# A change to a kernel

A Trainium2 kernel in raw Bass. Each change is traced through the code before it is run; then its result is given, and at the end why.

## The inputs

From the reference program:

~~~python
D_MODEL = 1024
BATCH = 1
SEQ = 256
DEPTH = 1
DEC_BATCH = 1
DEC_SEQ = 2048
PAST_LEN = 128
GRID_W = 64
EPS = 1e-6
N_HEADS = 8
N_KV_HEADS = 2
HEAD_DIM = 64
D_ATTN = N_HEADS * HEAD_DIM
D_KV = N_KV_HEADS * HEAD_DIM
Q_BLOCK = 128
ROPE_THETA = 10000.0
SSM_HEADS = 8
SSM_HEAD_DIM = 64
D_SSM = SSM_HEADS * SSM_HEAD_DIM
SSM_STATE = 64
SSM_GROUPS = 2
CONV_K = 5
CHUNK = 128
D_XBC = D_SSM + 2 * SSM_GROUPS * SSM_STATE
D_MIX = D_ATTN + D_SSM
D_IN_PROJ = D_ATTN + 2 * D_KV + D_SSM + D_XBC + 2 * SSM_HEADS
N_EGROUPS = 4
EXPERTS_PER_GROUP = 8
N_EXPERTS = N_EGROUPS * EXPERTS_PER_GROUP
TOP_K = 2
D_EXPERT = 512
MOE_BLOCK = 128
N_MOD = 6
kernel_name = "hymba_axial_gqa_bissd_hmoe_encoder"
~~~

The reference program's inputs, by name, type and shape:

~~~text
x_prompt: float32 [1, 256, 1024]
x_sample: float32 [1, 2048, 1024]
c_prompt: float32 [1, 1024]
c_sample: float32 [1, 1024]
w_ada: float32 [1, 1024, 6144]
b_ada: float32 [1, 6144]
norm1_g: float32 [1, 1024]
w_in: float32 [1, 1024, 2064]
q_norm_g: float32 [1, 64]
k_norm_g: float32 [1, 64]
attn_out_g: float32 [1, 512]
conv_w: float32 [1, 5, 1, 768]
conv_b: float32 [1, 768]
a_log: float32 [1, 2, 8]
dt_bias: float32 [1, 2, 8]
d_skip: float32 [1, 8]
ssm_norm_g: float32 [1, 512]
w_out: float32 [1, 1024, 1024]
norm2_g: float32 [1, 1024]
w_rg: float32 [1, 1024, 4]
b_rg: float32 [1, 4]
w_re: float32 [1, 4, 1024, 8]
b_re: float32 [1, 4, 8]
w1: float32 [1, 32, 1024, 512]
w3: float32 [1, 32, 1024, 512]
w2: float32 [1, 32, 512, 1024]
final_g: float32 [1024]
~~~

## The kernel

This version passes the check below. Parts that the changes do not touch are left out, as marked.

~~~python
import math
from contextlib import ExitStack
import numpy as np
import concourse.bass as bass
from concourse import mybir
F32 = mybir.dt.float32
I32 = mybir.dt.int32
F32R = mybir.dt.float32r
ALU = mybir.AluOpType
ACT = mybir.ActivationFunctionType
AX = mybir.AxisListType
P = 128
D = 1024
KC = D // P
# ... lines 15 to 18 left out
ST = 256
NST = T // ST
HD = 64
NH, NKV = 8, 2
NQK = NH + NKV
GRID_W = 64
THETA = 10000.0
SSM_H, SSM_G, SSM_N = 8, 2, 64
D_SSM = 512
D_XBC = D_SSM + 2 * SSM_G * SSM_N
XC = D_XBC // P
TAPS = 5
# ... lines 31 to 36 stand in the diff
NE = NG * EG
# ... lines 38 to 44 stand in the diff
def wait_alone(eng, sem, value, passed):
    if isinstance(value, int):
        wait(eng, sem, value)
    else:
        eng.wait_ge(sem, value)
        eng.sem_inc(passed, 1)
class Tally:
    def __init__(self, eng, sem):
        self.eng, self.sem, self.base, self.n = eng, sem, 0, 0
    def done(self, instruction):
        instruction.then_inc(self.sem, 1)
        self.n += 1
    def link(self, instruction):
        self.done(instruction)
        self.eng.wait_ge(self.sem, self.base + self.n)
    def here(self):
        return self.base + self.n
    def at(self, base):
# ... lines 63 to 68 stand in the diff
        def sb(name, shape, dt=F32):
            return ctx.enter_context(nc.sbuf_tensor(name, shape, dt))
# ... lines 71 to 92 stand in the diff
            for src in ("c_prompt", "c_sample", "norm1_g", "norm2_g", "conv_w", "conv_b", "attn_out_g", "ssm_norm_g"):
                n = math.prod(I[src].shape) // P
                flat = I[src]
# ... lines 96 to 98 left out
                sp.dma_start(rows[at:at + n, :], flat.rearrange("(r p) -> r p", p=P)).then_inc(rows_in, 16)
# ... lines 100 to 114 stand in the diff
            gp.memset(S["empty_slots"][:, :, 0], 0).then_inc(zeroed, 1)
            gp.memset(S["empty_slots"][:, :, 1], 2 * T).then_inc(zeroed, 1)
            gp.wait_ge(zeroed, 3)
            gp.memset(S["kT1"][HD:HD + 1, :, :].bitcast(F32), 1.0).then_inc(zeroed, 1)
            gp.wait_ge(zeroed, 4)
            gp.dma_start(R["row_ids"].rearrange("(p b) o -> p b o", p=P), S["empty_slots"][:, :, :]).then_inc(zero_out, 16)
# ... lines 121 to 173 stand in the diff
        for u in range(2):
# ... lines 175 to 177 left out
def input_phase(nc, I, S, R):
    ctx = ExitStack()
    with ctx:
        def sb(name, shape, dt=F32):
# ... lines 182 to 191 stand in the diff
        qr = sb("qk_rotated", [P, 2, NQK * HD])
        hst = sb("head_stat", [P, 2, 3, NQK])
        rope = sb("rope_tables", [P, S_SAMPLE // P, 2, HD // 2])
        gain = sb("qk_gain", [P, NQK, HD])
# ... lines 196 to 201 left out
        ps_x = ctx.enter_context(nc.psum_tensor("ps_x", [P, KC, P], F32))
        ps_q = ctx.enter_context(nc.psum_tensor("ps_qT", [P, NH, P], F32))
# ... lines 204 to 213 stand in the diff
        q_turned, k_turned, q_staged, k_kept = sem("q_turned"), sem("k_turned"), sem("q_staged"), sem("k_kept")
        conv_ready, tail_ready = sem("conv_ready"), sem("tail_ready")
        act_own, dve_own = sem("act_own"), sem("dve_own")
        block = ctx.enter_context(nc.Block())
        conv_rows = R["conv"].rearrange("(c p) t -> p c t", p=P)
# ... lines 219 to 230 stand in the diff
                sp.dma_start(gain[:, h0:h0 + n, :], src).then_inc(consts_in, 16)
# ... lines 232 to 238 stand in the diff
                    sp.dma_start(R["z"][rows, :], zs[:, j, :]).then_inc(z_out[j], 16)
                    wait_alone(sp, q_staged, s * 2 + j + 1, S["passed"])
                    sp.dma_start(R["qT"][:, :, rows], qTs[:, :, :]).then_inc(q_out, 16)
# ... lines 242 to 257 left out
            gp.memset(tail[:, :, :], 0.0).then_inc(pool_zero, 1)
# ... lines 259 to 265 stand in the diff
                own.link(act.activation(xhat[:, j, :], x[:, j, :], ACT.Square, accum_out=stat[:, j, 0:1]))
                own.link(act.activation(stat[:, j, 1:2], stat[:, j, 0:1], ACT.Ln, scale=1.0 / D, bias=S["eps"][:, :]))
                own.link(act.activation(stat[:, j, 2:3], stat[:, j, 1:2], ACT.Exp, scale=-0.5))
                act.activation(xhat[:, j, :], x[:, j, :], ACT.Identity, scale=stat[:, j, 2:3]).then_inc(xhat_ready, 1)
# ... lines 270 to 280 left out
            def head_rms(s, j):
                act.wait_ge(var_ready, s * 2 + j + 1)
                own.link(act.activation(hst[:, j, 1, :], hst[:, j, 0, :], ACT.Ln, scale=1.0 / HD, bias=S["eps"][:, :]))
                act.activation(hst[:, j, 2, :], hst[:, j, 1, :], ACT.Exp, scale=-0.5).then_inc(rms_ready, 1)
            def take_z(s, j):
# ... lines 286 to 296 stand in the diff
                    head_rms(s, j)
                    take_z(s, j)
                    if not (isinstance(s, int) and s == NST - 1):
# ... lines 300 to 308 left out
        def _(pe):
            w = S["w_in"]
            def turn_x(s, j):
                pe.wait_ge(xhat_ready, s * 2 + j + 1)
                wait(pe, n1_ready, s * 2 + j)
                for k in range(KC):
                    last = nc.tensor.transpose(ps_x[:, k, :], xhat[:, j, k * P:(k + 1) * P], S["ident"][:, :])
                last.then_inc(x_turned, 1)
            def project(p, j, r, parts):
                at = 0
                for c0, n in parts:
                    for k in range(KC):
                        last = nc.tensor.matmul(ps_o[:, r, at:at + n], n1T[:, p, k, j * P:(j + 1) * P], w[:, k, c0:c0 + n],
                                                start=(k == 0), stop=(k == KC - 1))
                    at += n
                last.then_inc(proj[r], 1)
            def project_xbc(s, p, r):
                for c in range(2):
                    c0 = C_XBC + (2 * r + c) * P
# ... lines 328 to 331 left out
            def turn_qk(s, j):
                wait_alone(pe, qr_ready, s * 2 + j + 1, S["passed"])
                wait_alone(pe, q_staged, s * 2 + j, S["passed"])
                for h in range(NH):
                    last = nc.tensor.transpose(ps_q[0:HD, h, :], qr[:, j, h * HD:(h + 1) * HD], S["ident"][:, :])
                last.then_inc(q_turned, 1)
                wait_alone(pe, k_kept, s * 2 + j, S["passed"])
# ... lines 339 to 358 stand in the diff
                pe.wait_ge(k_taken, s * 2 + 2)
# ... lines 360 to 366 left out
        def _(dve):
            own = Tally(dve, dve_own)
            split = Tally(dve, kq_own)
            PROLOGUE, FIRST, STEP = 1, 17, 13
# ... lines 371 to 378 stand in the diff
# ... lines 379 to 391 left out
                parts = [rot[:, n, :].rearrange("p (h a d) -> p h a d", h=NQK, a=2) for n in range(4)]
# ... lines 393 to 398 left out
            def keep_qk(s, j):
# ... lines 400 to 404 left out
                cols = bass.ds(s * ST + j * P, P)
# ... lines 406 to 423 left out
# ... lines 424 to 431 stand in the diff
                split.at(s * 4)
# ... lines 433 to 451 left out
def query_tiles(eng, n):
    for t in range(2 if n > 2 else 0):
        yield t, t
    if n > 4:
        with eng.Fori(1, n // 2 - 1) as i:
            for u in range(2):
# ... lines 458 to 464 stand in the diff
    GQ = NH // NKV
    W = GQ * P
    PART = min(512, KT * P)
    H = KT * P // PART
# ... lines 469 to 475 stand in the diff
    AFTER_LAST = range(NS, NS + D_OUT)
    ctx = ExitStack()
    with ctx:
        def sb(name, shape, dt=F32):
            return ctx.enter_context(nc.sbuf_tensor(f"{name}_{g}", shape, dt))
        def sem(name):
            return ctx.enter_context(nc.semaphore(f"{name}_{g}"))
# ... lines 483 to 485 left out
# ... lines 486 to 492 stand in the diff
# ... lines 493 to 495 left out
        ps_m = ctx.enter_context(nc.psum_tensor(f"ps_max_{g}", [P, 2, 512], F32))
        ps_s = ctx.enter_context(nc.psum_tensor(f"ps_scores_{g}", [P, 2, 1024], F32))
# ... lines 498 to 500 left out
        scores, exp_done, pv_done, acc_done = (sem(n) for n in ("scores", "exp_done", "pv_done", "acc_done"))
# ... lines 502 to 518 left out
        def _(sp):
            def load(dst, t, hi, done):
                rows = slice(0, HD) if hi else slice(HD, P)
# ... lines 522 to 529 left out
# ... lines 530 to 535 stand in the diff
                    load_q(t + 1, 1 - p)
                if not (isinstance(t, int) and t >= NQ - 2):
# ... lines 538 to 543 left out
            sp.wait_ge(o_taken, NQ * NKV)
# ... lines 545 to 550 stand in the diff
            def maximum(t, p, n):
                h, part = divmod(n, H)
# ... lines 553 to 556 left out
                k0 = first * P + part * PART
# ... lines 558 to 562 left out
                    last = nc.tensor.matmul(ps_m[HD:HD + 1, h // 4, (h % 4) * P:(h % 4 + 1) * P], nm[:, p, h:h + 1], S["ident"][:, :],
                                            start=(h % 4 == 0), stop=(h % 4 == 3), skip_group_check=True)
# ... lines 565 to 604 left out
            for t, p in query_tiles(pe, NQ):
                for n in range(NS):
# ... lines 607 to 611 left out
                    if n == ROW_STEP and not is_last(t):
# ... lines 613 to 618 stand in the diff
                act.wait_ge(row_ready, t + 1)
                act.activation(ql[HD:HD + 1, p, :, :], ps_m[HD:HD + 1, :, :].rearrange("p b (h n) -> p (b h) n", n=P), ACT.Copy).then_inc(q_ready, 1)
# ... lines 621 to 643 left out
        def _(dve):
# ... lines 645 to 680 left out
            nc.vector.tensor_tensor(fold[:, :], S["ident"][:, 0:HD], S["ident"][:, HD:P], ALU.add).then_inc(fold_ready, 1)
            for n in range(NM):
                maximum(0, 0, n)
            for t, p in query_tiles(dve, NQ):
                for n in range(NS):
# ... lines 686 to 688 left out
# ... lines 689 to 694 stand in the diff
def ssm_phase(nc, I, S, R):
    ctx = ExitStack()
    H, N2, W = SSM_H, 2 * SSM_H, D_SSM
    GW = W // SSM_G
    HG = SSM_H // SSM_G
    ACS, EA, DT, DTDE, CD = range(5)
    with ctx:
        def sb(name, shape, dt=F32):
            return ctx.enter_context(nc.sbuf_tensor(name, shape, dt))
        def sem(name):
            return ctx.enter_context(nc.semaphore(name))
        xb = S["x_and_B"][:, :].rearrange("p (c t) -> p c t", c=XC - 1)
        cT, stats, stb, y, masks = S["cT"], S["stats"], S["back_states"], S["y"], S["masks"]
        bias = sb("dt_bias_row", [P, N2])
# ... lines 709 to 731 left out
        xs_ready, sacs_ready, sm_ready, turned, xt_ready, cbm_ready, cbd_ready = (sem(n) for n in ("xs_ready", "sacs_ready", "sm_ready", "turned", "xt_ready", "cbm_ready", "cbd_ready"))
# ... lines 733 to 762 left out
                nc.gpsimd.tensor_tensor(sacs[:, :, :], S["ident"][:, :].rearrange("p (o n) -> p o n", o=1).to_broadcast([P, N2, P]),
                                        stats[:, bass.ds(c, 1), ACS, :].rearrange("p o h -> p (o h)").rearrange("p (h o) -> p h o", o=1).to_broadcast([P, N2, P]),
                                        ALU.mult).then_inc(sacs_ready, 1)
# ... lines 766 to 851 left out
                    nc.tensor.transpose(b_x[:, n * P:(n + 1) * P], xs[:, p, n, :], S["ident"][:, :])
                wait(pe, cbm_ready, c)
                nc.tensor.transpose(b_c[:, 0:P], xs[:, p, 4, :], S["ident"][:, :])
# ... lines 855 to 944 left out
            def weights(c, p, d):
                dve.wait_ge(cbm_ready, c + 1)
                dve.wait_ge(e_ready, c * 2 + d + 1)
                v4 = e[:, p, d].rearrange("p (g k) n -> p g k n", g=SSM_G)
                m4 = cbm[:, p, d].rearrange("p g (o n) -> p g o n", o=1).to_broadcast([P, SSM_G, HG, P])
                nc.vector.tensor_tensor(v4, v4, m4, ALU.mult).then_inc(g_ready, 1)
# ... lines 951 to 991 left out
    ctx = ExitStack()
    H, W = SSM_H, D_SSM
    GW, HG = W // SSM_G, SSM_H // SSM_G
    EA, CD = 1, 4
    SLOTS, PARTS = 4, 3
    with ctx:
        def sb(name, shape, dt=F32):
            return ctx.enter_context(nc.sbuf_tensor(name, shape, dt))
        def sem(name):
            return ctx.enter_context(nc.semaphore(name))
# ... lines 1002 to 1092 left out
    ctx = ExitStack()
    with ctx:
        def sb(name, shape, dt=F32):
            return ctx.enter_context(nc.sbuf_tensor(name, shape, dt))
        def sem(name):
            return ctx.enter_context(nc.semaphore(name))
# ... lines 1099 to 1115 left out
        ps_m = ctx.enter_context(nc.psum_tensor("ps_mixT", [P, KC, P], F32))
# ... lines 1117 to 1120 left out
        m_in, x_in, h_out, n2_out = ([sem(f"{n}{j}") for j in range(2)] for n in ("m_in", "res_in", "h_out", "n2_out"))
# ... lines 1122 to 1124 left out
        act_own, dve_own = sem("act_own_o"), sem("dve_own_o")
# ... lines 1126 to 1192 left out
                    last = nc.tensor.transpose(ps_m[:, k, :], m[:, p, k * P:(k + 1) * P], S["ident"][:, :])
# ... lines 1194 to 1198 left out
                    last = nc.tensor.transpose(ps_n[:, k, :], n2[:, p, k * P:(k + 1) * P], S["ident"][:, :])
                last.then_inc(n_turned, 1)
            def project(t, p):
                pe.wait_ge(mT_ready, t + 1)
                wait(pe, o_taken, t)
                for n in range(2):
                    for k in range(KC):
                        last = nc.tensor.matmul(ps_o[:, n * 512:(n + 1) * 512], mT[:, p, k, :], w[:, k, n * 512:(n + 1) * 512],
                                                start=(k == 0), stop=(k == KC - 1))
                last.then_inc(o_ready, 1)
# ... lines 1209 to 1278 left out
def load_weights(sp, I, S, e, j, names, done):
    for name in names:
        src = I[name][0, bass.ds(e, 1), :, :].rearrange("o (k p) n -> p (o k) n", p=P)
        n = D if name == "w2" else DE
        dst = S["w2"][:, j, :] if name == "w2" else S["w13"][:, j, ("w1", "w3").index(name), :]
        sp.dma_start(dst.rearrange("p (k n) -> p k n", n=n), src).then_inc(done, 16)
def route_phase(nc, I, S, R):
# ... lines 1286 to 1291 stand in the diff
        def sem(name):
            return ctx.enter_context(nc.semaphore(name))
# ... lines 1294 to 1309 left out
# ... lines 1310 to 1315 stand in the diff
            sem(n) for n in ("route_in", "route_chain", "route_act", "route_both", "route_counted", "slots_ready", "ids_ready", "tables_ready"))
        scattered = S["pool_dma"]["scattered"]
# ... lines 1318 to 1320 left out
        def _(sp):
# ... lines 1322 to 1332 stand in the diff
                gp.iota(ids[:, k, :, 0], [[P, NT]], base=0, channel_multiplier=1).then_inc(ids_ready, 1)
# ... lines 1334 to 1348 left out
        def _(pe):
            pe.wait_ge(loaded, 48)
            pe.wait_ge(both, 3)
            for n in range(2):
                part = big[:, 3, n * HT:(n + 1) * HT, :].rearrange("p c e -> p (c e)")
# ... lines 1354 to 1359 stand in the diff
            V = nc.vector
# ... lines 1361 to 1393 left out
            L(V.tensor_tensor(S["weights"][:, 1, :], S["weights"][:, 0, :], g1[:, 6, :], ALU.mult))
# ... lines 1395 to 1452 left out
# ... lines 1453 to 1458 stand in the diff
    MB = MAX_BLOCKS
    PIECES, RING, PW = 12, 3, 2048
    UP_END, DOWN_END = (3, 7), (9, 11)
    with ctx:
        def sb(name, shape, dt=F32):
            return ctx.enter_context(nc.sbuf_tensor(name, shape, dt))
        def sem(name):
            return ctx.enter_context(nc.semaphore(name))
# ... lines 1467 to 1481 left out
        ps_x = ctx.enter_context(nc.psum_tensor("ps_blockT", [P, KC // 2, P], F32))
# ... lines 1483 to 1486 left out
        xg_in, y_out = ([S["pool_dma"][f"{n}{j}"] for j in range(2)] for n in ("xg_in", "y_out"))
        idx_ready, didx_ready, yb_free = sem("idx_ready"), sem("didx_ready"), sem("yb_free")
        hi_done, lo_done, used, up_split, down_split = (sem(n) for n in ("w_hi_done", "w_lo_done", "w_used", "up_split", "down_split"))
        turned, xh_done, xl_done, sg_ready, h_ready, h_turned, hh_done, hl_done, y_taken = (
            sem(n) for n in ("block_turned", "xh_done", "xl_done", "sg_ready", "eh_ready", "h_turned", "hh_done", "hl_done", "y_taken"))
# ... lines 1492 to 1521 left out
# ... lines 1522 to 1529 stand in the diff
                gp.indirect_dma_start(xg[:, j, :], None, R["n2"], bass.IndirectOffsetOnAxis(ap=idx[:, j, 0:1], axis=0)).then_inc(xg_in[j], 16)
            def scatter(b, j, turn):
                nc.gpsimd.tensor_copy(didx[:, j, :].rearrange("p (a o) -> p a o", a=1), table[:, bass.ds(b, 1), :]).then_inc(didx_ready, 1)
# ... lines 1533 to 1537 left out
# ... lines 1538 to 1553 stand in the diff
            def turn(b, j, r, i):
                pe.wait_ge(xg_in[j], i * 16 + 16)
                wait(pe, xl_done, b * 2 + r)
                for k in range(KC // 2):
                    c0 = (r * KC // 2 + k) * P
                    last = nc.tensor.transpose(ps_x[:, k, :], xg[:, j, c0:c0 + P], S["ident"][:, :])
# ... lines 1560 to 1583 left out
                    last = nc.tensor.transpose(ps_h[:, c, :], hb[:, j, c * P:(c + 1) * P], S["ident"][:, :])
# ... lines 1585 to 1744 left out
    ctx = ExitStack()
    with ctx:
        def sb(name, shape, dt=F32):
            return ctx.enter_context(nc.sbuf_tensor(name, shape, dt))
        def sem(name):
            return ctx.enter_context(nc.semaphore(name))
# ... lines 1751 to 1761 left out
        ws_ready, a_ready, summed, gated, res_ready, st_ready, inv_ready, o_ready, act_own = (
            sem(n) for n in ("ws_ready", "a_ready", "summed", "gated", "res_ready", "st_ready_c", "inv_ready_c", "o_ready_c", "act_own_c"))
# ... lines 1764 to 1815 left out
            def weights(t, p, turn):
                wait(dve, summed, t - 2)
                dve_w = S["weights"][:, :, bass.ds(t, 1)].rearrange("p k o -> p (k o)")
                nc.vector.tensor_scalar(ws[:, p, :], dve_w, 1.0, None, ALU.mult).then_inc(ws_ready, 1)
# ... lines 1820 to 1839 left out
def clear_released(nc):
    numbers = sorted(nc.released_uncleared_semaphores)
    with nc.Block() as block:
        @block.gpsimd
        def _(gp):
            first = previous = numbers[0]
            for n in numbers[1:] + [None]:
                if n != previous + 1:
                    gp.sem_clear(range(first, previous + 1))
                    first = n
                previous = n if n is not None else previous
def program(nc, I, O):
    R = {name: nc.dram_tensor(f"scratch_{name}", shape, dt).ap() for name, shape, dt in (
        ("mod", (2, 6 * D), F32), ("qT", (P, NH, T), F32), ("z", (T, 512), F32), ("conv", (D_XBC, CONV_W), F32),
        ("mix", (T, D), F32), ("h", (T, D), F32), ("n2", (T, D), F32),
        ("y", (2 * T, D), F32), ("row_ids", (P * TABLE_BLOCKS, 2), I32))}
    S = {}
    keep = ExitStack()
    with keep:
        def sb(name, shape, dt=F32, stack=keep):
            S[name] = stack.enter_context(nc.sbuf_tensor(name, shape, dt))
        S["passed"] = keep.enter_context(nc.semaphore("passed"))
        S["pool_dma"] = {n: keep.enter_context(nc.semaphore(n)) for n in (
            "zero_out", "scattered", "xg_in0", "xg_in1", "y_out0", "y_out1")}
# ... lines 1864 to 1871 stand in the diff
        with mixer:
# ... lines 1873 to 1885 stand in the diff
            S["w_out"] = S["x_and_B"][:, 0:KC * D].rearrange("p (k n) -> p k n", k=KC)
            S["w_out_loaded"] = out.enter_context(nc.semaphore("w_out_loaded"))
# ... lines 1888 to 1897 left out
        sb("weights", [P, 2, NT])
# ... lines 1899 to 1932 left out
    I = {name: nc.dram_tensor(f"in_{name}", a.shape, mybir.dt.from_np(a.dtype), kind="ExternalInput").ap()
         for name, a in arrays.items()}
# ... lines 1935 to 1939 left out
~~~

## The check

Each version is built for the chip and then run in the instruction-level simulator with its race detector on. The run must end, and the outputs must be finite and agree with the reference within bounds. A version can fail by a data race, a semaphore race, a deadlock, NaN or inf, wrong values, a read of memory that it has not written, or a refusal by the build. The simulator fills memory that was never written with NaN and refuses most reads of bytes that still belong to an earlier tile.

## Change 1, to the kernel above

~~~diff
--- before.py
+++ after.py
@@ -31,6 +31,7 @@
 EPS = 1e-6
 C_Q, C_KV, C_Z, C_XBC, C_DT = 0, 512, 768, 1280, 2048
 D_PROJ = 2064
+W_IN_PARTS = ([(C_Q, 512)], [(C_KV, 256), (C_DT, 16)], [(C_Z, 512)], [(C_XBC, D_XBC)])
 CONV_BASE = (4, 268)
 CONV_W = CONV_BASE[1] + S_SAMPLE
 NG, EG = 4, 8
@@ -38,7 +39,9 @@
 DE = 512
 FC = DE // P
 MAX_BLOCKS = 2 * T // P + NE
-TABLE_BLOCKS = MAX_BLOCKS + 2
+MOD_FIRST, MOD_LAST, MOD_PART = 2 * D, 5 * D, 512
+MOD_SIDE = 3
+TABLE_BLOCKS = MAX_BLOCKS + 4
 def wait(eng, sem, value):
     if not (isinstance(value, int) and value <= 0):
         eng.wait_ge(sem, value)
@@ -63,6 +66,10 @@
         self.base, self.n = base, 0
 def rows_of(vector, n, length, offset=0):
     return bass.AP(tensor=vector.tensor, offset=offset, ap=[[0, n], [1, length]])
+def mod_cols(start, j):
+    return slice(start + j * MOD_PART, start + (j + 1) * MOD_PART)
+def side_rows(j):
+    return slice(j % MOD_SIDE * 32, j % MOD_SIDE * 32 + 2)
 def setup_phase(nc, I, S, R):
     ctx = ExitStack()
     with ctx:
@@ -71,22 +78,27 @@
         def sem(name):
             return ctx.enter_context(nc.semaphore(name))
         NV = 16 + 8 + 8 + TAPS * XC + XC + 4 + 4
+        HALF, SIDES = MOD_PART // 2, 2
         rows = sb("small_rows", [NV, P])
-        mrows = sb("mod_rows96", [96, P])
         sig = sb("c_sigmoid", [P, 16])
-        csilu = sb("c_silu", [P, 8, 2])
-        wada = sb("w_ada_tiles", [P, 3, KC, 512])
-        bada = sb("b_ada_rows", [2, 6 * D])
-        mrow = sb("mod_row", [2, 2, 512])
-        psum = ctx.enter_context(nc.psum_tensor("ps_setup", [P, 4, 512], F32))
+        csilu, x, xhat, stat, n1T = S["csilu"], S["x"], S["xhat"], S["norm_stat"], S["n1T"]
+        NJ = MOD_FIRST // MOD_PART
+        wada = sb("w_ada_tiles", [P, 3, KC, MOD_PART])
+        mod = sb("b_ada_and_mod", [P, NJ, HALF])
+        ps_c = ctx.enter_context(nc.psum_tensor("ps_cols", [P, 512], F32))
+        ps_m = ctx.enter_context(nc.psum_tensor("ps_mod", [P, 2, 512], F32))
+        ps_t = ctx.enter_context(nc.psum_tensor("ps_mod_cols", [P, 2 * KC, 2], F32))
+        ps_x = ctx.enter_context(nc.psum_tensor("ps_x_first", [P, 2, KC, P], F32))
         rows_in, w_in_sem = sem("rows_in"), [sem(f"wada_in{n}") for n in range(3)]
+        bada_in = sem("b_ada_in")
         cols_ready, cols_done, silu_ready = sem("cols_ready"), sem("cols_done"), sem("silu_ready")
         sig_ready = sem("sig_ready")
-        mod_ready, mod_done, mod_out = sem("mod_ready"), sem("mod_done"), [sem("mod_out0"), sem("mod_out1")]
-        mrows_in, mcols_ready, act_done = sem("mrows_in"), sem("mcols_ready"), sem("act_done")
-        zeroed, zero_out, dve_s = sem("zeroed"), S["pool_dma"]["zero_out"], sem("dve_setup")
-        NJ = 6 * D // 512
+        mod_ready, mod_done, mod_turned = sem("mod_ready"), sem("mod_done"), sem("mod_turned")
+        act_own, affine_ready = sem("act_setup"), sem("norm_affine_ready")
+        zeroed, zero_out = sem("zeroed"), S["pool_dma"]["zero_out"]
         block = ctx.enter_context(nc.Block())
+        def side(h):
+            return slice(h * 32, h * 32 + 2)
         @block.sync
         def _(sp):
             at = 0
@@ -100,15 +112,24 @@
                 at += n
             assert at == NV
             sp.dma_start(S["ident"][:, :], I["const_ident"]).then_inc(rows_in, 16)
-            sp.dma_start(bada[:, :], rows_of(I["b_ada"], 2, 6 * D)).then_inc(rows_in, 16)
             wv = I["w_ada"].rearrange("l (k p) n -> p (l k) n", p=P)
-            for j in range(NJ):
+            def load_ada(j):
                 if j >= 3:
                     sp.wait_ge(mod_ready, j - 2)
-                sp.dma_start(wada[:, j % 3], wv[:, :, j * 512:(j + 1) * 512]).then_inc(w_in_sem[j % 3], 16)
-                if j == 2:
-                    wi = I["w_in"].rearrange("l (k p) n -> p (l k) n", p=P)
-                    sp.dma_start(S["w_in"][:, :, :], wi).then_inc(S["w_in_loaded"], 16)
+                sp.dma_start(wada[:, j % 3], wv[:, :, mod_cols(0, j)]).then_inc(w_in_sem[j % 3], 16)
+            load_ada(0)
+            for h in range(SIDES):
+                src = bass.AP(tensor=I["b_ada"].tensor, offset=h * HALF, ap=[[0, 2], [MOD_PART, NJ], [1, HALF]])
+                sp.dma_start(mod[side(h), :, :], src).then_inc(bada_in, 16)
+            for j in range(2):
+                sp.dma_start(x[:, j, :], I["x_prompt"][0, j * P:(j + 1) * P, :]).then_inc(S["x_in"][j], 16)
+            for j in range(1, NJ):
+                load_ada(j)
+            wi = I["w_in"].rearrange("l (k p) n -> p (l k) n", p=P)
+            for n, parts in enumerate(W_IN_PARTS):
+                for c0, width in parts:
+                    sp.dma_start(S["w_in"][:, :, c0:c0 + width], wi[:, :, c0:c0 + width]).then_inc(S["w_in_loaded"][n], 16)
+            sp.dma_start(S["w_ada_ahead"][:, :, :], wv[:, 0:KC // 2, mod_cols(MOD_FIRST, 0)]).then_inc(S["ada_ahead_in"], 16)
         @block.gpsimd
         def _(gp):
             gp.memset(S["eps"][:, :], EPS).then_inc(zeroed, 1)
@@ -121,53 +142,74 @@
             gp.wait_ge(zero_out, 16)
         @block.tensor
         def _(pe):
-            pe.wait_ge(rows_in, 16 * 10)
-            nc.tensor.transpose(psum[:, 0, 0:NV], rows[:, :], S["ident"][0:NV, 0:NV]).then_inc(cols_ready, 1)
+            def turn_x(j):
+                pe.wait_ge(S["xhat_ready"], j + 1)
+                for k in range(KC):
+                    last = nc.tensor.transpose(ps_x[:, j, k, :], xhat[:, j, k * P:(k + 1) * P], S["ident"][:, :])
+                last.then_inc(S["x_turned"], 1)
+            def modulate(j):
+                pe.wait_ge(w_in_sem[j % 3], 16 * (j // 3 + 1))
+                wait(pe, mod_done, SIDES * (j - 1))
+                for k in range(KC):
+                    for h in range(SIDES):
+                        last = nc.tensor.matmul(ps_m[side(h), j % 2, 0:HALF], csilu[:, k, :], wada[:, j % 3, k, h * HALF:(h + 1) * HALF],
+                                                start=(k == 0), stop=(k == KC - 1))
+                last.then_inc(mod_ready, 1)
+            def turn_mod(j):
+                pe.wait_ge(mod_done, SIDES * (j + 1))
+                for r in range(MOD_PART // P):
+                    h, c = divmod(r, HALF // P)
+                    last = nc.tensor.transpose(ps_t[:, j * (MOD_PART // P) + r, :], mod[side(h), j, c * P:(c + 1) * P],
+                                               S["ident"][side(h), side(h)])
+                last.then_inc(mod_turned, 1)
+            pe.wait_ge(rows_in, 16 * 9)
+            nc.tensor.transpose(ps_c[:, 0:NV], rows[:, :], S["ident"][0:NV, 0:NV]).then_inc(cols_ready, 1)
             pe.wait_ge(silu_ready, 1)
             for j in range(NJ):
-                pe.wait_ge(w_in_sem[j % 3], 16 * (j // 3 + 1))
-                if j >= 2:
-                    pe.wait_ge(mod_done, j - 1)
-                for k in range(KC):
-                    last = nc.tensor.matmul(psum[0:2, 1 + j % 2, :], csilu[:, k, :], wada[:, j % 3, k, :],
-                                            start=(k == 0), stop=(k == KC - 1))
-                last.then_inc(mod_ready, 1)
-            pe.wait_ge(mrows_in, 16)
-            nc.tensor.transpose(psum[:, 3, 0:96], mrows[:, :], S["ident"][0:96, 0:96]).then_inc(mcols_ready, 1)
+                modulate(j)
+                if j > 0:
+                    turn_mod(j - 1)
+                if j >= NJ - 2:
+                    turn_x(j - (NJ - 2))
+            turn_mod(NJ - 1)
         @block.scalar
         def _(act):
+            own = Tally(act, act_own)
             act.wait_ge(cols_done, 1)
             act.activation(sig[:, :], S["cols"][:, 0:16], ACT.Sigmoid).then_inc(sig_ready, 1)
-            for j in range(NJ):
-                act.wait_ge(mod_done, j + 1)
-                act.dma_start(R["mod"][:, j * 512:(j + 1) * 512], mrow[:, j % 2, :]).then_inc(mod_out[j % 2], 16)
-            act.wait_ge(mod_out[0], 16 * (NJ // 2))
-            act.wait_ge(mod_out[1], 16 * (NJ // 2))
-            act.dma_start(mrows[:, :], R["mod"].rearrange("g (r p) -> (g r) p", p=P)).then_inc(mrows_in, 16)
+            act.wait_ge(zeroed, 1)
+            for j in range(2):
+                act.wait_ge(S["x_in"][j], 16)
+                own.link(act.activation(xhat[:, j, :], x[:, j, :], ACT.Square, accum_out=stat[:, j, 0:1]))
+                own.link(act.activation(stat[:, j, 1:2], stat[:, j, 0:1], ACT.Ln, scale=1.0 / D, bias=S["eps"][:, :]))
+                own.link(act.activation(stat[:, j, 2:3], stat[:, j, 1:2], ACT.Exp, scale=-0.5))
+                act.activation(xhat[:, j, :], x[:, j, :], ACT.Identity, scale=stat[:, j, 2:3]).then_inc(S["xhat_ready"], 1)
         @block.vector
         def _(dve):
-            own = Tally(dve, dve_s)
             dve.wait_ge(cols_ready, 1)
-            nc.vector.tensor_copy(S["cols"][:, :], psum[:, 0, 0:NV]).then_inc(cols_done, 1)
+            nc.vector.tensor_copy(S["cols"][:, :], ps_c[:, 0:NV]).then_inc(cols_done, 1)
             dve.wait_ge(cols_done, 1)
             dve.wait_ge(sig_ready, 1)
             nc.vector.tensor_tensor(csilu[:, :, :].rearrange("p k g -> p g k"),
                                     S["cols"][:, 0:16].rearrange("p (g k) -> p g k", g=2),
                                     sig[:, :].rearrange("p (g k) -> p g k", g=2), ALU.mult).then_inc(silu_ready, 1)
+            dve.wait_ge(bada_in, 16 * SIDES)
             for j in range(NJ):
                 dve.wait_ge(mod_ready, j + 1)
-                if j >= 2:
-                    dve.wait_ge(mod_out[j % 2], 16 * (j // 2))
-                nc.vector.tensor_tensor(mrow[:, j % 2, :], psum[0:2, 1 + j % 2, :],
-                                        bada[:, j * 512:(j + 1) * 512], ALU.add).then_inc(mod_done, 1)
-            dve.wait_ge(mcols_ready, 1)
-            mv = psum[:, 3, 0:96].rearrange("p (g m k) -> p g m k", g=2, m=6)
-            for n, (shift, scale, gain) in enumerate(((0, 1, 16), (3, 4, 24))):
-                for g in range(2):
-                    own.link(nc.vector.tensor_scalar(S["nscale"][:, n, g, :], mv[:, g, scale, :], 1.0, None, ALU.add))
-                    own.link(nc.vector.tensor_tensor(S["nscale"][:, n, g, :], S["nscale"][:, n, g, :],
-                                                     S["cols"][:, gain:gain + 8], ALU.mult))
-                    own.link(nc.vector.tensor_copy(S["nshift"][:, n, g, :], mv[:, g, shift, :]))
+                for h in range(SIDES):
+                    nc.vector.tensor_tensor(mod[side(h), j, :], ps_m[side(h), j % 2, 0:HALF], mod[side(h), j, :], ALU.add).then_inc(mod_done, 1)
+            dve.wait_ge(mod_turned, NJ)
+            mv = ps_t[:, :, :].rearrange("p (m k) g -> p m g k", m=2)
+            nc.vector.tensor_copy(S["nshift"][:, :, :], mv[:, 0]).then_inc(affine_ready, 1)
+            gains = S["cols"][:, 16:24].rearrange("p (o k) -> p o k", o=1).to_broadcast([P, 2, KC])
+            nc.vector.scalar_tensor_tensor(S["nscale"][:, :, :], mv[:, 1], 1.0, gains, ALU.add, ALU.mult).then_inc(affine_ready, 1)
+            dve.wait_ge(affine_ready, 2)
+            for j in range(2):
+                dve.wait_ge(S["x_turned"], j + 1)
+                for k in range(KC):
+                    last = nc.vector.tensor_scalar(n1T[:, 0, k, j * P:(j + 1) * P], ps_x[:, j, k, :], S["nscale"][:, 0, k:k + 1],
+                                                   S["nshift"][:, 0, k:k + 1], ALU.mult, ALU.add)
+                last.then_inc(S["n1_ready"], 1)
 def steps(eng):
     yield 0, 0, 0
     with eng.Fori(0, (NST - 3) // 2) as i:
@@ -182,10 +224,7 @@
             return ctx.enter_context(nc.sbuf_tensor(name, shape, dt))
         def sem(name):
             return ctx.enter_context(nc.semaphore(name))
-        x = sb("x_tiles", [P, 2, D])
-        xhat = sb("xhat", [P, 2, D])
-        stat = sb("norm_stat", [P, 2, 3])
-        n1T = sb("n1T", [P, 2, KC, ST])
+        x, xhat, stat, n1T = S["x"], S["xhat"], S["norm_stat"], S["n1T"]
         qk = sb("qk_raw", [P, 2, NQK * HD])
         qn = sb("qk_norm", [P, 2, NQK * HD])
         rot = sb("rotary_parts", [P, 4, NQK * HD // 2])
@@ -204,10 +243,10 @@
         ps_k = ctx.enter_context(nc.psum_tensor("ps_kT", [P, 4, P], F32))
         ps_o = ctx.enter_context(nc.psum_tensor("ps_proj", [P, 3, 512], F32))
         consts_in, pool_zero = sem("consts_in"), sem("pool_zero")
-        x_in, z_out = ([sem(f"{n}{j}") for j in range(2)] for n in ("x_in", "z_out"))
+        x_in, z_out = S["x_in"], [sem(f"z_out{j}") for j in range(2)]
         q_out = sem("q_out")
         conv_stored, tail_stored, kq_own = sem("conv_stored"), sem("tail_stored"), sem("qk_split")
-        xhat_ready, x_turned, n1_ready = sem("xhat_ready"), sem("x_turned"), sem("n1_ready")
+        xhat_ready, x_turned, n1_ready = S["xhat_ready"], S["x_turned"], S["n1_ready"]
         proj = [sem(f"proj_ready{r}") for r in range(3)]
         q_taken, k_taken, z_staged, raw_ready = sem("q_taken"), sem("k_taken"), sem("z_staged"), sem("raw_ready")
         var_ready, rms_ready, qr_ready = sem("head_var_ready"), sem("head_rms_ready"), sem("qr_ready")
@@ -219,12 +258,10 @@
         SAMPLE_STEPS = range(1, NST)
         @block.sync
         def _(sp):
-            def load_x(s, g):
+            def load_x(s):
                 for j in range(2):
-                    src = I["x_sample"][0, bass.ds((s - 1) * ST + j * P, P), :] if g else I["x_prompt"][0, j * P:(j + 1) * P, :]
                     wait_alone(sp, xhat_ready, s * 2 - 1 + j, S["passed"])
-                    sp.dma_start(x[:, j, :], src).then_inc(x_in[j], 16)
-            load_x(0, 0)
+                    sp.dma_start(x[:, j, :], I["x_sample"][0, bass.ds((s - 1) * ST + j * P, P), :]).then_inc(x_in[j], 16)
             sp.dma_start(rope[:, :, :, :], I["const_rope"]).then_inc(consts_in, 16)
             for h0, n, name in ((0, NH, "q_norm_g"), (NH, NKV, "k_norm_g")):
                 src = bass.AP(tensor=I[name].tensor, offset=0, ap=[[0, P], [0, n], [1, HD]])
@@ -232,7 +269,7 @@
             for s, p, g in steps(sp):
                 last = isinstance(s, int) and s == NST - 1
                 if not last:
-                    load_x(s + 1, 1)
+                    load_x(s + 1)
                 for j in range(2):
                     rows = bass.ds(s * ST + j * P, P)
                     wait_alone(sp, z_staged, s * 2 + j + 1, S["passed"])
@@ -259,7 +296,7 @@
         @block.scalar
         def _(act):
             own = Tally(act, act_own)
-            PROLOGUE, STEP = 6, 8
+            STEP = 8
             def norm(s, j):
                 act.wait_ge(x_in[j], (s + 1) * 16)
                 wait(act, x_turned, s * 2 + j - 1)
@@ -286,11 +323,8 @@
                 act.wait_ge(proj[2], s * 3 + j + 1)
                 wait(act, z_out[j], s * 16)
                 act.activation(zs[:, j, :], ps_o[:, 2, :], ACT.Copy).then_inc(z_staged, 1)
-            norm(0, 0)
-            norm(0, 1)
-            assert own.n == PROLOGUE
             for s, p, g in steps(act):
-                own.at(PROLOGUE + s * STEP)
+                own.at(s * STEP)
                 for j in range(2):
                     take_q(s, j)
                     take_kv(s, j)
@@ -339,20 +373,24 @@
                 for h in range(NKV):
                     last = nc.tensor.transpose(ps_k[0:HD, h, :], qr[:, j, (NH + h) * HD:(NH + h + 1) * HD], S["ident"][:, :])
                 last.then_inc(k_turned, 1)
-            pe.wait_ge(S["w_in_loaded"], 16)
-            turn_x(0, 0)
-            turn_x(0, 1)
+            def weights(s, n):
+                if isinstance(s, int) and s == 0:
+                    pe.wait_ge(S["w_in_loaded"][n], 16 * len(W_IN_PARTS[n]))
             for s, p, g in steps(pe):
                 pe.wait_ge(n1_ready, s * 2 + 2)
                 for j in range(2):
                     wait(pe, q_taken, s * 2 + 1) if j else wait(pe, raw_ready, s * 3 - 2)
-                    project(p, j, 0, [(C_Q, 512)])
+                    weights(s, 0)
+                    project(p, j, 0, W_IN_PARTS[0])
                     if j == 1:
                         turn_qk(s, 0)
                     wait(pe, k_taken, s * 2 + 1) if j else wait(pe, raw_ready, s * 3 - 1)
-                    project(p, j, 1, [(C_KV, 256), (C_DT, 16)])
+                    weights(s, 1)
+                    project(p, j, 1, W_IN_PARTS[1])
                     wait(pe, z_staged, s * 2 + 1) if j else wait(pe, raw_ready, s * 3)
-                    project(p, j, 2, [(C_Z, 512)])
+                    weights(s, 2)
+                    project(p, j, 2, W_IN_PARTS[2])
+                weights(s, 3)
                 pe.wait_ge(q_taken, s * 2 + 2)
                 project_xbc(s, p, 0)
                 turn_qk(s, 1)
@@ -371,8 +409,8 @@
             def affine(s, p, g, j):
                 dve.wait_ge(x_turned, s * 2 + j + 1)
                 for k in range(KC):
-                    last = nc.vector.tensor_scalar(n1T[:, p, k, j * P:(j + 1) * P], ps_x[:, k, :], S["nscale"][:, 0, g, k:k + 1],
-                                                   S["nshift"][:, 0, g, k:k + 1], ALU.mult, ALU.add)
+                    last = nc.vector.tensor_scalar(n1T[:, p, k, j * P:(j + 1) * P], ps_x[:, k, :], S["nscale"][:, g, k:k + 1],
+                                                   S["nshift"][:, g, k:k + 1], ALU.mult, ALU.add)
                 last.then_inc(n1_ready, 1)
             def heads(s, g, j):
                 dve.wait_ge(q_taken, s * 2 + j + 1)
@@ -424,8 +462,6 @@
             own.link(nc.vector.tensor_scalar(gain[:, 0:NH, :], gain[:, 0:NH, :], HD ** -0.5, None, ALU.mult))
             dve.wait_ge(pool_zero, 1)
             nc.vector.sem_inc(conv_ready, 1)
-            affine(0, 0, 0, 0)
-            affine(0, 0, 0, 1)
             for s, p, g in steps(dve):
                 last = isinstance(s, int) and s == NST - 1
                 own.at(PROLOGUE + FIRST + (s - 1) * STEP if g else PROLOGUE)
@@ -458,7 +494,7 @@
                 yield i * 2 + u, u
     for t in (n - 2, n - 1):
         yield t, t % 2
-def attention_phase(nc, S, R, g):
+def attention_phase(nc, I, S, R, g):
     first = NT0 * g
     NQ = (NT - NT0) if g else NT0
     KT = NQ
@@ -469,7 +505,8 @@
     NM = NH * H
     HALF = KT // 2
     NS = NKV * HALF
-    SLOTS = 8
+    SLOTS = 8 if g else 4
+    NJ = 0 if g else (MOD_LAST - MOD_FIRST) // MOD_PART
     M_STEPS = max(1, NS - 2)
     ROW_STEP = NS - 2 if NS > 4 else NS - 1
     D_ADD, D_PV, D_OT, D_TURN, D_OUT = (1, 2, 3, 4, 5) if HALF > 5 else [1] * 5
@@ -486,7 +523,13 @@
         mx = sb("part_max", [P, 2, NH, H])
         nm = sb("neg_max", [P, 2, NH])
         pf = sb("probs", [P, SLOTS, 2 * W])
-        acc = sb("prob_sums", [P, 2 * W])
+        acc = sb("prob_sums", [P, 2 * W]) if HALF > 1 else None
+        if NJ:
+            wada = sb("w_ada_rest", [P, NJ * KC - KC // 2, MOD_PART])
+            bada = sb("b_ada_rest", [P, NJ // MOD_SIDE, MOD_PART])
+            mrow = sb("mod_row_rest", [P, NJ // MOD_SIDE, MOD_PART])
+            ada_in, bada_in = [sem(f"ada_rest_in{n}") for n in range(NJ // MOD_SIDE)], sem("b_ada_rest_in")
+            mod_ready, mod_done, mod_out = sem("mod_rest_ready"), sem("mod_rest_done"), sem("mod_rest_out")
         accf = sb("prob_sums_folded", [P, NKV, GQ, P])
         oT = sb("attn_T", [P, NKV, GQ, P])
         den = sb("denominators", [P, NKV, GQ])
@@ -530,6 +573,11 @@
             load_for_max(0, 0)
             load_q(0, 0)
             load_for_max(1, 1)
+            wv = I["w_ada"].rearrange("l (k p) n -> p (l k) n", p=P)
+            for j in range(NJ):
+                sp.dma_start(bada[side_rows(j), j // MOD_SIDE, :], rows_of(I["b_ada"], 2, MOD_PART, MOD_FIRST + j * MOD_PART)).then_inc(bada_in, 16)
+                k0 = 0 if j else KC // 2
+                sp.dma_start(wada[:, j * KC + k0 - KC // 2:(j + 1) * KC - KC // 2, :], wv[:, k0:, mod_cols(MOD_FIRST, j)]).then_inc(ada_in[j // MOD_SIDE], 16)
             for t, p in query_tiles(sp, NQ):
                 if not is_last(t):
                     wait_alone(sp, scores, t * NS, S["passed"])
@@ -545,6 +593,11 @@
             sp.dma_start(R["mix"][(NQ + first - 1) * P:(NQ + first) * P, 0:NH * HD], ob[:, 1, :, :].rearrange("p h d -> p (h d)")).then_inc(stored[1], 16)
             for p in range(2):
                 sp.wait_ge(stored[p], 16 * NQ // 2)
+            for j in range(NJ):
+                sp.wait_ge(mod_done, j + 1)
+                sp.dma_start(R["mod"][:, mod_cols(MOD_FIRST, j)], mrow[side_rows(j), j // MOD_SIDE, :]).then_inc(mod_out, 16)
+            if NJ:
+                sp.wait_ge(mod_out, 16 * NJ)
         @block.tensor
         def _(pe):
             kT1, kT2 = S["kT1"], S["kT2"]
@@ -613,6 +666,17 @@
                         row(t + 1, 1 - p)
             for step in AFTER_LAST:
                 follow(NQ - 1, 1, step)
+            for n in range(NJ // MOD_SIDE):
+                pe.wait_ge(ada_in[n], 16 * MOD_SIDE)
+                if n == 0:
+                    pe.wait_ge(S["ada_ahead_in"], 16)
+                    pe.wait_ge(exp_done, NQ * NS)
+                for k in range(KC):
+                    for j in range(n * MOD_SIDE, (n + 1) * MOD_SIDE):
+                        at = j * KC + k - KC // 2
+                        w = wada[:, at, :] if at >= 0 else S["w_ada_ahead"][:, k, :]
+                        last = nc.tensor.matmul(ps_s[side_rows(j), n, 0:MOD_PART], S["csilu"][:, k, :], w, start=(k == 0), stop=(k == KC - 1))
+                last.then_inc(mod_ready, 1)
         @block.scalar
         def _(act):
             def take_row(t, p):
@@ -689,6 +753,11 @@
                     follow(t, p, n)
             for step in AFTER_LAST:
                 follow(NQ - 1, 1, step)
+            for j in range(NJ):
+                dve.wait_ge(mod_ready, j // MOD_SIDE + 1)
+                dve.wait_ge(bada_in, 16 * NJ)
+                nc.vector.tensor_tensor(mrow[side_rows(j), j // MOD_SIDE, :], ps_s[side_rows(j), j // MOD_SIDE, 0:MOD_PART],
+                                        bada[side_rows(j), j // MOD_SIDE, :], ALU.add).then_inc(mod_done, 1)
         @block.gpsimd
         def _(gp):
             gp.memset(ones[:, :], 1.0).then_inc(ones_ready, 1)
@@ -1286,6 +1355,7 @@
     ctx = ExitStack()
     NR = NG + NE
     MB = TABLE_BLOCKS
+    NJ = (6 * D - MOD_LAST) // MOD_PART
     with ctx:
         def sb(name, shape, dt=F32):
             return ctx.enter_context(nc.sbuf_tensor(name, shape, dt))
@@ -1310,6 +1380,11 @@
         ebi = sb("block_expert_int", [P, MB], I32)
         bt = S["block_table"]
         ids = sb("assignment_ids", [P, 2, NT, 2], I32)
+        wada = sb("w_ada_last", [P, NJ, KC, MOD_PART])
+        bada = sb("b_ada_last", [P, MOD_PART])
+        mrow = sb("mod_row_last", [P, MOD_PART])
+        ps_g = ctx.enter_context(nc.psum_tensor("ps_mod_last", [P, MOD_PART], F32))
+        ada_in, mod_ready, mod_done, mod_out = (sem(n) for n in ("ada_last_in", "mod_last_ready", "mod_last_done", "mod_last_out"))
         ps_r = ctx.enter_context(nc.psum_tensor("ps_ranks", [P, 2, 512], F32))
         ps_t = ctx.enter_context(nc.psum_tensor("ps_totals", [P, 2, 512], F32))
         loaded, chain, act_s, both, counted, slots_ready, ids_ready, tables_ready = (
@@ -1322,11 +1397,19 @@
             sp.dma_start(rank_w[:, :], I["const_rank"]).then_inc(loaded, 16)
             sp.dma_start(ones[:, :], I["const_masks"][:, 2, :]).then_inc(loaded, 16)
             sp.dma_start(tables[:, :], rows_of(I["const_tables"], P, 12 + MB)).then_inc(loaded, 16)
+            for j in range(NJ):
+                cols = mod_cols(MOD_LAST, j)
+                sp.dma_start(bada[side_rows(j), :], rows_of(I["b_ada"], 2, MOD_PART, cols.start)).then_inc(ada_in, 16)
+                sp.dma_start(wada[:, j], I["w_ada"].rearrange("l (k p) n -> p (l k) n", p=P)[:, :, cols]).then_inc(ada_in, 16)
             sp.wait_ge(tables_ready, 1)
             for j in range(2):
                 e = sp.value_load(S["turn_expert"][0:1, j:j + 1], min_val=0, max_val=NE - 1)
                 load_weights(sp, I, S, e, j, ("w1", "w3"), S["up_in"][j])
                 load_weights(sp, I, S, e, j, ("w2",), S["down_in"][j])
+            for j in range(NJ):
+                sp.wait_ge(mod_done, j + 1)
+                sp.dma_start(R["mod"][:, mod_cols(MOD_LAST, j)], mrow[side_rows(j), :]).then_inc(mod_out, 16)
+            sp.wait_ge(mod_out, 16 * NJ)
         @block.gpsimd
         def _(gp):
             for k in range(2):
@@ -1354,6 +1437,11 @@
                 nc.tensor.matmul(ps_r[:, n, 0:HT * NE], rank_w[:, :], part, start=True, stop=True)
                 last = nc.tensor.matmul(ps_t[:, n, 0:HT * NE], ones[:, :], part, start=True, stop=True)
             last.then_inc(counted, 1)
+            pe.wait_ge(ada_in, 32 * NJ)
+            for k in range(KC):
+                for j in range(NJ):
+                    last = nc.tensor.matmul(ps_g[side_rows(j), :], S["csilu"][:, k, :], wada[:, j, k, :], start=(k == 0), stop=(k == KC - 1))
+            last.then_inc(mod_ready, 1)
         @block.vector
         def _(dve):
             own = Tally(dve, chain)
@@ -1453,6 +1541,10 @@
             L(V.tensor_tensor(turns[:, 1, :], turns[:, 1, :], turns[:, 2, :], ALU.add))
             L(V.tensor_copy(S["turn_expert"][:, :], turns[:, 0, :]))
             V.tensor_copy(S["first_block"][:, 0:NE], turns[:, 1, :]).then_inc(tables_ready, 1)
+            dve.wait_ge(mod_ready, 1)
+            dve.wait_ge(ada_in, 32 * NJ)
+            for j in range(NJ):
+                V.tensor_tensor(mrow[side_rows(j), :], ps_g[side_rows(j), :], bada[side_rows(j), :], ALU.add).then_inc(mod_done, 1)
             dve.wait_ge(tables_ready, 1)
 def expert_phase(nc, I, S, R):
     ctx = ExitStack()
@@ -1522,8 +1614,7 @@
         def _(gp):
             n = pairs(gp)
             def gather(b, j, turn):
-                if not isinstance(turn, int):
-                    wait_alone(gp, xg_in[j], turn * 16, S["passed"])
+                wait_alone(gp, xg_in[j], turn * 16, S["passed"])
                 nc.gpsimd.tensor_copy(idx[:, j, :].rearrange("p (a o) -> p a o", a=1), table[:, bass.ds(b, 1), :]).then_inc(idx_ready, 1)
                 wait_alone(gp, idx_ready, b + 1, S["passed"])
                 wait_alone(gp, turned, b * 2 - 2, S["passed"])
@@ -1538,16 +1629,17 @@
             gp.wait_ge(table_in, 16)
             gather(0, 0, 0)
             gather(1, 1, 0)
+            gather(2, 0, 1)
             with gp.Fori(0, n) as i:
-                for j in range(2):
-                    gather(i * 2 + 2 + j, j, i + 1)
+                gather(i * 2 + 3, 1, i + 1)
+                gather(i * 2 + 4, 0, i + 2)
                 for j in range(2):
                     scatter(i * 2 + j, j, i)
                 for j in range(2):
                     gp.wait_ge(y_out[j], i * 16 + 16)
                     gp.sem_inc(yb_free, 1)
             for j in range(2):
-                wait_alone(gp, xg_in[j], n * 16 + 16, S["passed"])
+                wait_alone(gp, xg_in[j], n * 16 + (32 - 16 * j), S["passed"])
         @block.tensor
         def _(pe):
             n = pairs(pe)
@@ -1864,8 +1956,9 @@
         sb("ident", [P, P])
         sb("eps", [P, 1])
         sb("cols", [P, 16 + 8 + 8 + TAPS * XC + XC + 4 + 4])
-        sb("nscale", [P, 2, 2, KC])
-        sb("nshift", [P, 2, 2, KC])
+        sb("csilu", [P, 8, 2])
+        sb("nscale", [P, 2, KC])
+        sb("nshift", [P, 2, KC])
         sb("dt_raw", [P, NT, 2 * SSM_H])
         sb("empty_slots", [P, TABLE_BLOCKS, 2], I32)
         mixer = ExitStack()
@@ -1873,13 +1966,22 @@
             sb("kT1", [HD + 1, NKV, T], F32R, stack=mixer)
             sb("kT2", [P, NKV, T], F32R, stack=mixer)
             sb("v", [P, NT, NKV * HD], stack=mixer)
+            sb("w_ada_ahead", [P, KC // 2, MOD_PART], stack=mixer)
+            S["ada_ahead_in"] = mixer.enter_context(nc.semaphore("ada_ahead_in"))
             with ExitStack() as first:
                 sb("w_in", [P, KC, D_PROJ], stack=first)
-                S["w_in_loaded"] = first.enter_context(nc.semaphore("w_in_loaded"))
+                S["w_in_loaded"] = [first.enter_context(nc.semaphore(f"w_in_loaded{n}")) for n in range(len(W_IN_PARTS))]
+                sb("x", [P, 2, D], stack=first)
+                sb("xhat", [P, 2, D], stack=first)
+                sb("norm_stat", [P, 2, 3], stack=first)
+                sb("n1T", [P, 2, KC, ST], stack=first)
+                S["x_in"] = [first.enter_context(nc.semaphore(f"x_in{j}")) for j in range(2)]
+                for name in ("xhat_ready", "x_turned", "n1_ready"):
+                    S[name] = first.enter_context(nc.semaphore(name))
                 setup_phase(nc, I, S, R)
                 input_phase(nc, I, S, R)
             for g in range(2):
-                attention_phase(nc, S, R, g)
+                attention_phase(nc, I, S, R, g)
         sb("logits", [P, NT, NG + NE])
         with ExitStack() as out:
             sb("x_and_B", [P, (XC - 1) * T], stack=out)
~~~

### Trace

1. Hunks in order.
- Constants: `W_IN_PARTS`, `MOD_FIRST/LAST/PART` = 2048/5120/512, `MOD_SIDE` 3, `TABLE_BLOCKS` + 2; helpers `mod_cols`, `side_rows`.
- Setup allocation: `mod` [P,4,256], PSUM `ps_c`, `ps_m`, `ps_t`, `ps_x`; `bada_in`, `mod_turned`, `affine_ready`; NJ = 4.
- Setup SP: `load_ada`, bias into `mod`, prompt `x`, `w_in` in parts, `w_ada_ahead`.
- Setup PE, ACT, DVE: `modulate`, `turn_mod`, `turn_x`; first norm; 3-D `nscale`/`nshift`; first affine.
- Input phase: shared `x`, `xhat`, `stat`, `n1T` and semaphores; prologues dropped; `weights(s, n)`.
- Attention g=0: `SLOTS` 4, `acc` None, six modulation parts through `ps_s`.
- Route: last two parts through `ps_g`.
- Expert: gathers run one block further ahead.
- Program: new shared tensors.

2. `rows_in`. Eight row DMAs plus `ident` make 9; the bias DMA left, so `16 * 9` is the full count.

3. PSUM space in setup. `ps_c` 1 bank, `ps_m` 2, `ps_t` 128 bytes, `ps_x` 8 KiB = 4 banks. With `ps_t` rounded to a bank the total is 8 of 8. Whether the builder aligns `ps_x` after a 128-byte tensor is not printed.

4. `wada` ring. j=3 reuses slot 0 after `mod_ready >= 1`, raised by the last matmul of `modulate(0)`; the Trainium skill, page "PSUM — Partial Sum Buffer", states that matmuls complete in program order. PE waits: j=0..2 need 16, j=3 needs 32 on `w_in_sem[0]`, whose second DMA is issued only after the first was consumed. Closed.

5. `ps_m`. Does `modulate(2)` overwrite bank 0 under DVE's add? It waits `mod_done >= 2`, both adds of j=0. j=3 waits 4, both adds of j=1. The two groups interleave in one bank with two `start` flags, but sit at partitions 0-1 and 32-33, quadrants 0 and 1, which the same page calls independent. Both use the full 128 rows, so one row tile.

6. `mod`. DMA writes, `dve.wait_ge(bada_in, 32)` precedes the in-place adds; each add touches its own `[side(h), j]`. `turn_mod(j)` waits `2(j+1)`. Operands `mod[32:34]` and `ident[32:34, 32:34]` start on the same partition, and the block is an identity.

7. `turn_mod` and row tiles. r = 0,1 have h=0 (operands at partition 0), r = 2,3 have h=1 (partition 32). With a contraction of 2 rows these are row tiles (0,·) and (32,·). All four write `ps_t[:, j*4+r, :]`, one bank, all 128 partitions, 2 fp32 columns each, and no wait stands between r=1 and r=2. The PSUM page warns that TensorE writes from different row tiles into one bank and quadrant need software ordering, with silently wrong results at 1-2 columns. That is a real hazard on the chip. The check runs in the simulator; the bytes are disjoint and the engine is one. Whether the detector models row-tile bank conflicts, the Trainium skill does not say. It stays a possible fault.

8. Layout. Part j, r gives k-index j*4+r; parts 0-1 are columns 0..1023 (shift, old index 0), parts 2-3 scale (old index 1). `"p (m k) g -> p m g k"` gives `mv[:,0]` shift, `mv[:,1]` scale, times `cols[16:24]`, matching the old (0,1,16). DVE reads after `mod_turned >= 4`; the PE then writes `ps_t` no more. `affine_ready >= 2` orders the same-engine read. The second-norm set n=1 is dropped; only `affine` indices change in the diff, and any other reader is left out.

9. First norm. ACT waits `zeroed >= 1` for `eps`. `zeroed` is raised by four Pool memsets, the first three unlinked. Can another memset meet the 1? The `eps` memset is first on the queue and the increments come from one engine; an unprinted line may also sit between. A small semaphore-race suspicion remains. `x_in[j]` 16, `xhat_ready` 1,2, `x_turned` 1,2, `n1_ready` 1,2 follow in a chain; PE order modulate(2), turn_mod(1), turn_x(0), modulate(3), turn_mod(2), turn_x(1), turn_mod(3) needs only DVE adds that precede DVE's `mod_turned` wait, so no cycle. DVE reads `ps_x[:,0]` only after `turn_mod(3)`, the last PE write.

10. Input phase. The semaphores enter at 16,16 and 2,2,2, the values the removed prologues left. `load_x(1)` waits `xhat_ready` 1, 2; `norm(1,j)` waits `x_in` 32. Six links moved to `act_setup`, so `own.at(s * 8)` starts at 0. DVE's `affine` had no links; PROLOGUE 1 stands. Input `ps_x` is a new tensor with fewer early uses. `weights(0,n)` waits 16, 32, 16, 16, the full counts, at `steps`' int s=0, before each first read.

11. Attention g=0. NQ=2, HALF=1, NS=2, total steps 4, so 4 slots suffice. `acc` is None; its uses are left out. `wada` has 44 rows: j=0 writes rows 0..3 from k 4..7, j=1 rows 4..11, j=5 rows 36..43. Read `at = j*8+k-4`: j=0,k<4 uses `w_ada_ahead[:,k]` after `ada_ahead_in`. `ada_in[n]` gets three DMAs, wait 48; `bada_in` six, wait 96. `ps_s` is written after `exp_done >= 4`; the increments are left out, the count equals NQ·NS. n=0 uses bank 0, n=1 bank 2, quadrants 0-2. DVE reads bank 0 while PE writes bank 2. Stores wait `mod_done >= j+1`, final wait 96. SBUF grows by about 96 KiB; the total cannot be formed.

12. `R["mod"]`. Columns 0..2047 are no longer written. Columns 2048..5119 land in attention g=0, before the output phase; 5120.. in route, before combine. The readers are left out; columns 0..2047 served the first norm, now on chip.

13. Route. Four DMAs, waits 64 on PE and DVE. `ps_g` is one more bank, groups in quadrants 0 and 1. SP waits `tables_ready`, then `mod_done`; DVE's adds follow `tables_ready` and need only PE. No cycle. `csilu` is kept.

14. Expert gathers. `gather(2,0,1)` now waits `xg_in[0] >= 16` and `turned >= 2`, both turns of block 0, before overwriting `xg[:,0]`. For turn 0, `wait` skips 0. Trip 0: gather(3) waits `xg_in[1]` 16, `turned` 4; gather(4) waits `xg_in[0]` 32, `turned` 6, the turns of block 2, before scatter(0). Does the PE turn block 2 without `yb_free` of trip 0? If down(0) and down(1) need no `yb_free`, turn(2) is reachable; the PE order is left out. Last trip: gather(2n+2) waits `turned >= 4n+2`, the turns of block 2n, one past the last. This needs a PE lookahead; the third prologue gather also waits on turn(0) before the loop. The old last gather 2n+1 waited 4n. Whether the PE turns block 2n lies in lines not printed. End counts: slot 0 has n+2 gathers (16n+32), slot 1 n+1 (16n+16), as written. Index 2n+2 ≤ MAX_BLOCKS+2 < TABLE_BLOCKS.

15. Weighing. Every printed count closes. No fault is certain. Open items in order of meeting: the row-tile writes into `ps_t` (step 7), unordered by any line; `zeroed >= 1`; the `turned >= 4n+2` wait, deciding lines unseen. Step 7 is the only fault the printed lines show fully, comes in the first phase, and holds for every j, against an explicit rule on bank conflicts between row tiles. The forecast is a PSUM bank conflict at `turn_mod`, with a pass the next most likely.

Verdict before the run: it fails with a data race (chance of passing: 42 in 100).

### Result

The version failed with a data race.

~~~text
PsumBankConflict: PSUM bank conflict (core 0): PE WRITE(ps_mod_cols) and the earlier PE WRITE(ps_mod_cols) both use PSUM bank 3, partitions 0-31, and nothing orders them: the earlier instruction is PE instruction #35 and engine PE is only synchronized with PE instructions through #17. PSUM collision: two Tensor Engine matmuls from different row tiles (stationary operands at SBUF partitions 0 and 32, tiling mode 32x128) write the same PSUM bank quadrant (partitions 0-127 and 0-127) without ordering. The PE array runs different row tiles of one tiling mode concurrently; on trn2 this is NRT error 1004 (PSUM_COLLISION) at 4 or more fp32 columns per matmul and silently wrong sums at 1-2 columns.
Prior Instruction I-127 :  PE Matmult out=[dt.float32@ps_mod_cols_set+2:[[32, 128], [1, 2]]] in=[dt.float32@ident_set:[[128, 2], [1, 2]], dt.float32@b_ada_and_mod_set+128:[[1024, 2], [1, 128]]] start_tensor_calc=True stop_tensor_calc=True is_transpose=True tile_size=(32, 128) tile_position=(0, 0) 
Current Instruction I-128 :  PE Matmult out=[dt.float32@ps_mod_cols_set+4:[[32, 128], [1, 2]]] in=[dt.float32@ident_set+4128:[[128, 2], [1, 2]], dt.float32@b_ada_and_mod_set+32768:[[1024, 2], [1, 128]]] start_tensor_calc=True stop_tensor_calc=True is_transpose=True tile_size=(32, 128) tile_position=(32, 0) 
~~~

## Trying a fix

Step 7 found this fault. Instructions I-127 (position (0, 0), `mod[side(0)]`) and I-128 (position (32, 0), `mod[side(1)]`) are its r=1 and r=2 of `turn_mod(0)`, in bank 3. Both this switch and the return at the next part need a wait on completion.

~~~diff
--- before.py
+++ after.py
@@ -158,9 +158,10 @@
             def turn_mod(j):
                 pe.wait_ge(mod_done, SIDES * (j + 1))
-                for r in range(MOD_PART // P):
-                    h, c = divmod(r, HALF // P)
-                    last = nc.tensor.transpose(ps_t[:, j * (MOD_PART // P) + r, :], mod[side(h), j, c * P:(c + 1) * P],
-                                               S["ident"][side(h), side(h)])
-                last.then_inc(mod_turned, 1)
+                for h in range(SIDES):
+                    wait(pe, mod_turned, SIDES * j + h)
+                    for c in range(HALF // P):
+                        last = nc.tensor.transpose(ps_t[:, (j * SIDES + h) * (HALF // P) + c, :], mod[side(h), j, c * P:(c + 1) * P],
+                                                   S["ident"][side(h), side(h)])
+                    last.then_inc(mod_turned, 1)
             pe.wait_ge(rows_in, 16 * 9)
             nc.tensor.transpose(ps_c[:, 0:NV], rows[:, :], S["ident"][0:NV, 0:NV]).then_inc(cols_ready, 1)
@@ -199,5 +200,5 @@
                 for h in range(SIDES):
                     nc.vector.tensor_tensor(mod[side(h), j, :], ps_m[side(h), j % 2, 0:HALF], mod[side(h), j, :], ALU.add).then_inc(mod_done, 1)
-            dve.wait_ge(mod_turned, NJ)
+            dve.wait_ge(mod_turned, SIDES * NJ)
             mv = ps_t[:, :, :].rearrange("p (m k) g -> p m g k", m=2)
             nc.vector.tensor_copy(S["nshift"][:, :, :], mv[:, 0]).then_inc(affine_ready, 1)
~~~

Each pair of transposes on one side raises `mod_turned` once, and the PE waits for every earlier raise before it changes row tile, so each switch is ordered. The total is 2 * 4 = 8, which the Vector engine now awaits. The PE waits only on its own earlier work, so no cycle arises, and column indices stay the same. The remaining risk is a hidden later fault, chiefly the `turned` wait of the last expert gather, whose PE lines are left out. A pass is more likely. Chance of passing: 72 in 100.

The patched version passed the check.

The run confirms that completion waits cure the conflict and keep the change; the patched version was not run on a chip. TensorE now waits before each change of side until its earlier transposes into `ps_t` are done. Whether the wait on return to side 0 was needed, after the 128-row matmuls or transposes between two parts, no run tested alone. The matmuls that the change adds to attention and route contract over 128 rows, so they need no such wait.

## Why change 1 failed

The Trainium skill, page "PSUM — Partial Sum Buffer", gives the rule: TensorE writes from different row tiles may not meet in one bank and quadrant, and queue order does not keep them apart. Before the change, both setup transposes had operands that start at partition 0 and wrote different banks, so no second row tile existed. A chip is at risk too: each transpose writes two fp32 columns, and at one or two columns per matmul the measured outcome is silently wrong sums.

The trace in hindsight. The forecast was right, and step 7 decided it. Its open doubt, whether the detector models this conflict, is settled: it does. One remark of step 9 was false: no unprinted line can sit after the `eps` memset, since it is line 114, the last of its hunk, and the `empty_slots` memsets follow it directly. The SBUF figure of step 11 was false as a growth: the new `wada`, `bada` and `mrow` take 96 KiB per partition, but four fewer slots of `pf` and the dropped `acc` give back 20 KiB, so attention g=0 grows by 76 KiB, with 8 KiB more for the shared `w_ada_ahead`. The doubts over `zeroed >= 1` (step 9) and `turned >= 4n+2` (step 14) concern code that the patched version keeps, so the simulator accepted both; that settles nothing about the chip. Steps 8, 11, 12 and 14 rested on left-out lines, and step 3 on the builder's alignment, and said so; the eight-bank total of step 3 built.

To carry over. When a change issues small-contraction matmuls or transposes whose SBUF operands start at different 32-partition offsets, list the PSUM bank and quadrants each one writes. Two row tiles of one tiling mode that write one bank quadrant must be kept apart, for instance by separate banks or by a wait or an explicit drain between them, even with disjoint columns.
